# A change to a kernel

A Trainium2 kernel in raw Bass. Each change is traced through the code before it is run; then its result is given, and at the end why.

## The inputs

From the reference program:

~~~python
D_MODEL = 1024
BATCH = 1
SEQ = 1024
DEPTH = 1
GRID_W = 64
N_MEM = 256
HEAD_DIM = 64
NA_HEADS = 8
NA_WIDTH = NA_HEADS * HEAD_DIM
NA_KH = 8
NA_KW = 16
RW_HEADS = 4
RW_WIDTH = RW_HEADS * HEAD_DIM
RW_LORA_W = 64
RW_LORA_A = 64
RW_LORA_G = 128
RW_PROJ = 3 * RW_WIDTH + 2 * RW_LORA_W + 2 * RW_LORA_A + RW_LORA_G
MEM_HEADS = 4
MEM_WIDTH = MEM_HEADS * HEAD_DIM
D_MIX = NA_WIDTH + RW_WIDTH + MEM_WIDTH
P_IN = 3 * NA_WIDTH + RW_PROJ + MEM_WIDTH
MOE_GROUPS = 4
MOE_EXPERTS_PER_GROUP = 4
MOE_EXPERTS = MOE_GROUPS * MOE_EXPERTS_PER_GROUP
MOE_TOP_K = 2
MOE_D_FF = 512
MOE_BLOCK = 128
RMS_EPS = 1e-6
RW_GN_EPS = 64e-5
kernel_name = 'hybrid_natten_rwkv7_hmoe_encoder'
~~~

The reference program's inputs, by name, type and shape:

~~~text
x: float32 [1, 1024, 1024]
mem: float32 [1, 256, 1024]
attn_norm_w: float32 [1, 1024]
w_in: float32 [1, 1024, 2944]
na_q_norm_w: float32 [1, 64]
na_k_norm_w: float32 [1, 64]
na_rpb: float32 [1, 8, 15, 31]
rw_mu_prev: float32 [1, 1152]
rw_mu_next: float32 [1, 1152]
rw_w0: float32 [1, 2, 256]
rw_w2: float32 [1, 2, 64, 256]
rw_a0: float32 [1, 2, 256]
rw_a2: float32 [1, 2, 64, 256]
rw_g2: float32 [1, 128, 256]
rw_k_k: float32 [1, 256]
rw_k_a: float32 [1, 256]
rw_r_k: float32 [1, 4, 64]
rw_ln_w: float32 [1, 256]
rw_ln_b: float32 [1, 256]
mem_norm_w: float32 [1, 1024]
w_mem_kv: float32 [1, 1024, 512]
mem_q_norm_w: float32 [1, 64]
mem_k_norm_w: float32 [1, 64]
w_out: float32 [1, 1024, 1024]
ffn_norm_w: float32 [1, 1024]
moe_w_group: float32 [1, 1024, 4]
moe_b_group: float32 [1, 4]
moe_w_expert: float32 [1, 1024, 16]
moe_b_expert: float32 [1, 16]
moe_w_gate: float32 [1, 16, 1024, 512]
moe_w_up: float32 [1, 16, 1024, 512]
moe_w_down: float32 [1, 16, 512, 1024]
~~~

## The kernel

This version passes the check below. Parts that the changes do not touch are left out, as marked.

~~~python
from contextlib import ExitStack
import math
import concourse.bass as bass
from concourse import mybir
F32 = mybir.dt.float32
I32 = mybir.dt.int32
ALU = mybir.AluOpType
ACT = mybir.ActivationFunctionType
AX = mybir.AxisListType
ds = bass.ds
P = 128
D = 1024
KD = D // P
SEQ = 1024
TT = SEQ // P
NMEM = 256
HD = 64
GRID_W = 64
# ... lines 19 to 23 left out
C_Q, C_K, C_V, C_RW, C_MQ, C_ALL = 0, 4, 8, 12, 21, 23
# ... lines 25 to 31 left out
ROW = 64
# ... lines 33 to 78 left out
SIDE_Q = 8
NQ = GRID_W // SIDE_Q
LEFT, MID, RIGHT = 0, 1, 2
PITCH, PAD = 32, 8
KEY_WIDTH = [KW, KW + SIDE_Q - 1, KW]
def key_rows(R):
    first = window_start(SIDE_Q * R)
    return first, window_start(SIDE_Q * R + SIDE_Q - 1) + KH - first
def column_start(c):
    return min(max(c - KW // 2, 0), GRID_W - KW)
def key_columns(t):
    first = column_start(SIDE_Q * t)
    return first, column_start(SIDE_Q * t + SIDE_Q - 1) + KW - first
def kind(t):
    return LEFT if t == 0 else RIGHT if t == NQ - 1 else MID
def key_count(v, R):
    return key_rows(R)[1] * key_columns((0, 1, NQ - 1)[v])[1]
COLUMN_ORDER = [0, NQ - 1, *range(1, NQ - 1)]
# ... lines 97 to 102 left out
SIDE = 32
def step_chunk(i, d):
    return i if d == 0 else NCH - 1 - i
def bias_background(pool, s, filled):
    neg = s.inp["neg_fill"].rearrange("c d k -> c (d k)")
    n = 0
    for v in (LEFT, MID, RIGHT):
        e = 2 if v == MID else 4
        for R in range(2):
            flat = s.bias_dram[v, R].rearrange("h q n -> (h q) n").rearrange("(b a e) n -> b a (e n)", a=HALF_P, e=e)
# ... lines 113 to 118 left out
def bias_columns(eng, s, v, placed):
    rpb = s.inp["na_rpb"]
    H = 2 * NA_PAIRS
    width, at, skip, run = (KEY_WIDTH[v], 0, KW // 2 - 1, KW) if v == MID else (PITCH, 1, SIDE_Q if v == LEFT else 0, KW + SIDE_Q - 1)
    t = s.bias_columns[MID] if v == MID else s.bias_wide[v]
    dst = bass.AP(t.tensor, at, [[15 * H * width + 1, SIDE_Q], [width, 15 * H], [1, run]])
    src = bass.AP(rpb.tensor, skip, [[0, SIDE_Q], [31, 15 * H], [1, run]])
    eng.dma_start(dst, src).then_inc(placed, 16)
def bias_rows(eng, s, r, placed):
    R = r // SIDE_Q
# ... lines 129 to 131 left out
    for v in (LEFT, MID, RIGHT):
        width = KEY_WIDTH[v]
        n = count * width
        dst = bass.AP(s.bias_dram[v, R].tensor, r % SIDE_Q * SIDE_Q * n + (start - first) * width, [[HALF_P * n, H], [n, SIDE_Q], [1, KH * width]])
        src = bass.AP(s.bias_columns[v].tensor, (start - r + KH - 1) * width, [[15 * width, H], [15 * H * width, SIDE_Q], [1, KH * width]])
# ... lines 137 to 144 left out
MEM_TILES = NMEM // P
# ... lines 146 to 148 left out
def projection(nc, s):
    with ExitStack() as c:
# ... lines 151 to 162 left out
        ps = c.enter_context(nc.psum_tensor("pj_ps", [P, 2, 2, 512], F32))
        ps_n = c.enter_context(nc.psum_tensor("pj_ps_n", [P, SEQ], F32))
        ps_g = c.enter_context(nc.psum_tensor("pj_ps_g", [P, 2, 512], F32))
        loaded = [sem(f"loaded{u}") for u in range(2)]
        bias_filled, stored = s.bias_filled, s.unit_stored
# ... lines 168 to 178 left out
        row_sum, row_std, row_inv, row_normed, row_turned, row_stored = (
            sem("row_" + n) for n in ("sum", "std", "inv", "normed", "turned", "stored"))
# ... lines 181 to 183 left out
        sq, std = s.mixT[:, 0, :], s.mixT[:, 1, :]
        go = s.mixT[:, 2, :]
        dt = s.mixT[:, 3, :].rearrange("p (g j) -> p g j", j=SIDE)
# ... lines 187 to 194 left out
        v_rows = [s.mixT[:, n, :] for n in (3, 2, 0, 1)]
# ... lines 196 to 209 left out
        kv_w = s.mixT[:, 0:4, :].rearrange("p a n -> p (a n)").rearrange("p (k n) -> p k n", k=KD)
# ... lines 211 to 217 left out
        def kk(p):
            return s.mixT[:, 6 + p, :]
# ... lines 220 to 227 left out
        def _(pool):
# ... lines 229 to 231 left out
            for p in range(RW_PAIRS):
                pool.wait_ge(kk_ready, p + 1)
                for d in range(2):
                    pool.wait_ge(taken, (9 if p else 5) + d)
                    if p:
                        pool.wait_ge(round_done, 11 + d)
                        pool.wait_ge(stored[d], 16)
                    pool.tensor_tensor(unit[d][:, :, F_B, :], chunks(kk(p)), chunks(a[d]), ALU.mult).then_inc(b_ready, 1)
                for d in range(2):
# ... lines 241 to 248 left out
                    pool.dma_start(s.p_dram[2 * d + p].rearrange("c p k -> p c k"), unit[d][:, :, :, :].rearrange("p c f t -> p c (f t)"))\
                        .then_inc(stored[d], 16)
            for d in range(2):
                pool.wait_ge(stored[d], 32)
        @block.sync
        def _(sp):
            def through_dram(p, dst):
# ... lines 256 to 258 left out
                if p:
                    sp.wait_ge(stored[0], 32)
# ... lines 261 to 265 left out
            def load_rows(n):
                rows = s.inp["mem"][n * P:(n + 1) * P, :] if n < MEM_TILES else s.inp["x"][(n - MEM_TILES) * P:(n - MEM_TILES + 1) * P, :]
                sp.dma_start(raw[n], rows).then_inc(rows_in[n], 16)
# ... lines 269 to 276 left out
            for t, col in enumerate(ORDER[:PLAIN_TILES]):
# ... lines 278 to 296 left out
                if 4 <= t < 4 + SIDE_Q:
                    for r in (t - 4, t - 4 + SIDE_Q):
# ... lines 299 to 314 left out
        def _(pe):
# ... lines 316 to 340 left out
            def couplings(d, p):
# ... lines 342 to 346 left out
                for ch in range(NCH):
                    q0, q1 = ch % 2 * CHUNK, (ch % 2 + 1) * CHUNK
                    for h in range(2):
                        p0, p1 = h * HD, (h + 1) * HD
                        mm = pe.matmul(ps_g[q0:q1, h, ch // 2 * CHUNK:(ch // 2 + 1) * CHUNK], unit[d][p0:p1, ch, left, :], unit[d][p0:p1, ch, right, :],
                                       start=True, stop=True)
                mm.then_inc(round_done, 1)
            def turn_values(p, part):
                begin()
                for k in range(8):
                    tok = slice((part * 8 + k) * CHUNK, (part * 8 + k + 1) * CHUNK)
                    for h in range(2):
                        p0, p1 = h * HD, (h + 1) * HD
                        mm = pe.matmul(ps_g[p0:p1, h, k * HD:(k + 1) * HD], s.proj[p0:p1, S_V + p, tok], s.ident[p0:p1, p0:p1], start=True, stop=True)
# ... lines 361 to 378 left out
            def item_sums(t):
                n, rows, _ = item(t)
# ... lines 381 to 383 left out
                for q in range(rows.shape[1] // 512):
# ... lines 385 to 460 left out
        def _(act):
# ... lines 462 to 486 left out
            def gate(p):
                act.wait_ge(round_done, 13 + p)
                act.activation(s.mixT[:, 4 + p, :].rearrange("p (a n) -> p a n", a=2), ps_g[:, :, :], ACT.Copy).then_inc(taken, 1)
            def values(p, part):
                act.wait_ge(round_done, (19 if p else 15) + part)
                for h in range(2):
                    p0, p1 = h * HD, (h + 1) * HD
                    o = act.activation(vt[p0:p1, p, part * 8:(part + 1) * 8, :].rearrange("p c v -> p (c v)"), ps_g[p0:p1, h, :], ACT.Copy)
# ... lines 495 to 508 left out
            for m in range(2):
                act.activation(s.mv[:, m, :], ps[:, 1, 1, m * 256:(m + 1) * 256], ACT.Copy).then_inc(values_out, 1)
            for t, col in enumerate(ORDER):
                if item(t) is not None:
                    n, rows, _ = item(t)
                    ln = rows.shape[1]
# ... lines 515 to 520 left out
                    act.activation(sq[:, 0:ln], rows, ACT.Square).then_inc(squared, 1)
# ... lines 522 to 531 left out
                if item(t) is not None:
                    n, rows, _ = item(t)
                    ln = rows.shape[1]
# ... lines 535 to 537 left out
                    last = act.activation(std[:, 0:512], ps_n[:, 0:512], ACT.Sqrt, bias=s.eps, scale=1.0 / HD)
                    if ln > 512:
                        for h in range(2):
                            o, p0 = (1 - h) * HD, h * HD
                            last = act.activation(std[p0:p0 + HD, 512:], ps_n[o:o + HD, 512:], ACT.Sqrt, bias=s.eps[p0:p0 + HD, :], scale=1.0 / HD)
                    last.then_inc(std_ready, 1)
# ... lines 544 to 558 left out
                both = ps[:, t % 2, :, :].rearrange("p a b -> p (a b)")
                if t < RW_TILES:
                    act.wait_ge(prepared, 1)
                    act.activation(s.proj[:, col, :], both, ACT.Copy, scale=keep[:, col - C_RW:col - C_RW + 1]).then_inc(out0, 1)
                else:
# ... lines 564 to 568 left out
                    if col < C_K:
                        for R in range(2):
                            o = act.activation(s.proj[:, col, R * 512:(R + 1) * 512].rearrange("p (t r c) -> p r t c", r=SIDE_Q, c=SIDE_Q),
                                               ps[:, t % 2, R, :].rearrange("p (r t c) -> p r t c", r=SIDE_Q, c=SIDE_Q), ACT.Copy)
                        o.then_inc(plain_out, 1)
                    else:
                        act.activation(v_rows[t - PLAIN_TILES] if t >= PLAIN_TILES else s.proj[:, col, :], both, ACT.Copy).then_inc(plain_out, 1)
# ... lines 576 to 597 left out
        def _(dve):
# ... lines 599 to 612 left out
            def normalise(t):
                n, rows, weight = item(t)
                ln = rows.shape[1]
                dve.wait_ge(std_ready, n + 1)
                then(dve.reciprocal(std[:, 0:ln], std[:, 0:ln]))
                dve.scalar_tensor_tensor(out=rows, in0=rows, scalar=weight, in1=std[:, 0:ln], op0=ALU.mult, op1=ALU.mult).then_inc(normed, 1)
# ... lines 619 to 626 left out
            def cumulate(d, p):
                dve.wait_ge(taken, (7 if p else 1) + d)
                if p:
                    dve.wait_ge(round_done, 11 + d)
                    dve.wait_ge(stored[d], 16)
# ... lines 632 to 655 left out
            def mask(d, p):
# ... lines 657 to 659 left out
                for q in range(4):
                    p0, p1 = q * SIDE, (q + 1) * SIDE
                    out = dt[p0:p1, d * 16:(d + 1) * 16, :].rearrange("p (h k) j -> p h k j", h=2)
                    src = ps_g[p0:p1, :, :].rearrange("p h (k c) -> p h k c", c=CHUNK)[:, :, :, q % 2 * SIDE:(q % 2 + 1) * SIDE]
                    below = s.below[p0:p1, :].unsqueeze(1).unsqueeze(1).to_broadcast([SIDE, 2, 8, SIDE])
# ... lines 665 to 667 left out
            def identity(p):
                flat = ti[p].rearrange("p i j -> p (i j)")
                dve.wait_ge(round_done, 14)
                if p:
                    dve.wait_ge(stored[0], 32)
# ... lines 673 to 675 left out
            def invert_rows(p, rows):
                for i in rows:
                    tm = tmp[:, 0:i * i].rearrange("p (c j) -> p c j", j=i)
                    then(dve.tensor_tensor(tm, am[p][:, i:i + 1, 0:i].to_broadcast([P, i, i]), ti[p][:, 0:i, 0:i], ALU.mult))
                    then(dve.tensor_reduce(ti[p][:, 0:i, i], tm, AX.X, ALU.add))
# ... lines 681 to 688 left out
                dve.tensor_scalar(even[n % 2], raw[n], row_st[:, n, 2:3], None, ALU.mult).then_inc(row_normed, 1)
            def store_rows(n):
                dve.wait_ge(row_turned, n + 1)
                dst, weight = (memT[:, :, n * P:(n + 1) * P], "mem_w") if n < MEM_TILES else (s.hT[:, :, (n - MEM_TILES) * P:(n - MEM_TILES + 1) * P], "attn_w")
                dve.tensor_tensor(dst, turn_ps[n % 2], s.par(weight, KD).unsqueeze(2).to_broadcast([P, KD, P]), ALU.mult).then_inc(row_stored, 1)
            norm_rows(0)
            for n in range(1, NORM_TILES):
                norm_rows(n)
                store_rows(n - 1)
                if n == MEM_TILES + 3:
                    dve.wait_ge(kv_done, 2)
                    for j in range(2):
                        dve.tensor_copy(s.mkT[:, j, :], ps[:, 1, 0, j * NMEM:(j + 1) * NMEM]).then_inc(keys_out, 1)
            store_rows(NORM_TILES - 1)
            dve.tensor_copy(s.key_rows[:, :], s.keys)
            for n, name in enumerate(("naq_w", "mq_w")):
                then(dve.tensor_scalar(qw[:, n:n + 1], s.par(name, 1), HD ** -0.5, None, ALU.mult))
            then(dve.tensor_tensor(keep[:, :], s.par("mu_p", RWC), s.par("mu_n", RWC), ALU.add))
            dve.tensor_scalar(keep[:, :], keep[:, :], -1.0, 1.0, ALU.mult, ALU.add).then_inc(prepared, 1)
            dve.wait_ge(kv_done, 4)
            then(dve.memset(go, 1.0))
            then(dve.memset(chunks(go)[:, :, 0:1], 0.0))
            shifted(0)
            normalise(1)
            shifted(1)
            scale_key(0)
            cumulate(0, 0)
            shifted(2)
            scale_key(1)
            cumulate(1, 0)
            key_direction(0)
            shifted(3)
            key_direction(1)
            shifted(4)
            for d in range(2):
                scale_products(d, 0)
            for d in range(2):
                update_key(d, 0)
            sum_keys(0)
            shifted(5)
            shifted(6)
            shifted(7)
            mask(0, 0)
            cumulate(0, 1)
            mask(1, 0)
            shifted(8)
            cumulate(1, 1)
            identity(0)
            invert_rows(0, range(1, 14))
            normalise(10)
            scale_products(0, 1)
            update_key(0, 1)
            normalise(11)
            scale_products(1, 1)
            update_key(1, 1)
            sum_keys(1)
            normalise(12)
            invert_rows(0, range(14, 19))
            normalise(13)
            invert_rows(0, range(19, 23))
            normalise(14)
            invert_rows(0, range(23, 27))
            normalise(15)
            invert_rows(0, range(27, 30))
            normalise(16)
            invert_rows(0, range(30, 32))
            finish(0)
            mask(0, 1)
            normalise(17)
            mask(1, 1)
            normalise(18)
            identity(1)
            invert_rows(1, range(1, 17))
            normalise(19)
            invert_rows(1, range(17, 32))
            finish(1)
MEMORY_STEPS = [(True, j, t) for j in range(MEM_PAIRS) for t in range(NQ)]
NEAR_STEPS = [(False, j, t) for t in COLUMN_ORDER for j in range(NA_PAIRS)]
STEPS = MEMORY_STEPS + NEAR_STEPS
# ... lines 768 to 773 stand in the diff
        def sb(name, shape):
            return c.enter_context(nc.sbuf_tensor(f"at_{name}", shape, F32))
        def sem(name):
            return c.enter_context(nc.semaphore(f"at_{name}"))
        widest = [key_count(MID, R) for R in range(2)]
        padded = [-(-w // HALF_P) * HALF_P for w in widest]
        tables = [sb(f"table{v}", [P, NA_PAIRS, sum(key_count(v, R) for R in range(2))]) for v in range(3)]
        nothing = sb("nothing", [P, NMEM])
        vring = [*[s.proj[:, C_V + n // 2, n % 2 * 512:(n % 2 + 1) * 512] for n in range(8)], *[sb(f"vring{n}", [P, 512]) for n in range(8, 5 * V_SLOTS)]]
        ssb = [sb(f"ssb{R}", [P, 2, max(widest[R], NMEM)]) for R in range(2)]
        pr_near = [sb(f"pr{R}", [P, 3, padded[R]]) for R in range(2)]
        pr_mem = [sb(f"prm{R}", [P, 3, NMEM]) for R in range(2)]
        ptb = sb("ptb", [P, 2, 2, 320])
        nm = sb("nm", [P, 2, 4])
        rs = sb("rs", [P, 3, 2])
        inv = sb("inv", [P, 2, 2])
        diag = sb("diag", [P, 2, 2, HALF_P])
        spare = sb("spare", [P, 1])
        ps_s = c.enter_context(nc.psum_tensor("at_ps_s", [P, 2, 2, 512], F32))
        ps_t = c.enter_context(nc.psum_tensor("at_ps_t", [P, 2, 512], F32))
        ps_o = c.enter_context(nc.psum_tensor("at_ps_o", [P, 2, 512], F32))
        table_in = [sem(f"table{v}") for v in range(3)]
        nothing_in, near_zeroed = (sem(n) for n in ("nothing_in", "near_zeroed"))
        zeroed, scored, biased, exped, inverted, scaled, turned, pt_ready, summed, stored = (
            sem(n) for n in ("zeroed", "scored", "biased", "exped", "inverted", "scaled", "turned", "pt", "summed", "stored"))
        nc.all_engine_barrier()
        block = c.enter_context(nc.Block())
        N = len(STEPS)
        Z = 6
        def slot(R, h):
            return h if R == 0 else 1 - h
        def keys_of(k, R):
            mem, j, t = STEPS[k]
            return NMEM if mem else key_count(kind(t), R)
        def pieces(k, R):
            return -(-keys_of(k, R) // HALF_P)
        def pr(k, R):
            return (pr_mem if STEPS[k][0] else pr_near)[R]
        def near(k):
            return k - len(MEMORY_STEPS)
        def values(i):
            return [n for n, (t, R, a) in enumerate(V_TILES) if t == COLUMN_ORDER[i]]
        def landed(i):
            return 16 * sum(len(values(m)) for m in range(i % V_SLOTS, i + 1, V_SLOTS))
        @block.sync
        def _(sp):
            for i in range(2):
                load_products(sp, s, i)
            sp.wait_ge(s.ring_zeroed, 1)
            for i in range(2):
                load_inverses(sp, s, i)
            n = 0
            for v in (LEFT, RIGHT, MID):
                at = 0
                for R in range(2):
                    keys = key_count(v, R)
                    src = s.bias_dram[v, R].rearrange("(j a) q n -> a q j n", a=2)
                    for h in range(2):
                        p0 = slot(R, h) * HALF_P
                        sp.wait_ge(scored, TABLE_STEPS[n])
                        n += 1
                        sp.dma_start(tables[v][p0:p0 + HALF_P, :, at:at + keys], src[h]).then_inc(table_in[v], 16)
                    at += keys
        @block.gpsimd
        def _(pool):
            pool.memset(nothing[:, :], 0.0).then_inc(nothing_in, 1)
            pool.memset(s.ring[:, :, :, :], 0.0).then_inc(s.ring_zeroed, 1)
            for R in range(2):
                pool.memset(pr_near[R][:, :, :], 0.0).then_inc(near_zeroed, 1)
            pool.wait_ge(s.values_stored, 64)
            for i, t in enumerate(COLUMN_ORDER):
                for m, n in enumerate(values(i)):
                    rows = P if m < 4 else HALF_P
                    if i < V_SLOTS:
                        pool.wait_ge(summed, 1 + 4 * i + m)
                    else:
                        pool.wait_ge(summed, len(MEMORY_STEPS) + (i - V_SLOTS + 1) * NA_PAIRS + min(m, NA_PAIRS - 1))
                    pool.indirect_dma_start(out=vring[i % V_SLOTS * 5 + m][0:rows, :], out_offset=None, in_=s.v_dram,
                                            in_offset=bass.IndirectOffsetOnAxis(ap=s.key_rows[0:rows, n:n + 1], axis=0)).then_inc(s.v_in[i % V_SLOTS], 16)
            pool.wait_ge(scored, len(MEMORY_STEPS))
            for i in range(2):
                load_exchanged(pool, s, i)
                fill_identity(pool, s, i)
        @block.tensor
        def _(pe):
            def scores(k):
                mem, j, t = STEPS[k]
                if k >= 2:
                    pe.wait_ge(biased, 2 * (k - 1))
                for R in range(2):
                    n = keys_of(k, R)
                    r0, nr = key_rows(R)
                    c0, width = key_columns(t)
                    for h in range(2):
                        p0, p1 = h * HALF_P, (h + 1) * HALF_P
                        o0 = slot(R, h) * HALF_P
                        rows = R if not mem or h == 0 else 1 - R
                        q = s.proj[p0:p1, (C_MQ if mem else C_Q) + j, (rows * NQ + t) * HALF_P:(rows * NQ + t + 1) * HALF_P]
                        if mem:
                            mm = pe.matmul(ps_s[o0:o0 + HALF_P, k % 2, R, 0:n], q, s.mkT[p0:p1, j, :], start=True, stop=True)
                        else:
                            grid = s.proj[p0:p1, C_K + j, :].rearrange("p (r c) -> p r c", c=GRID_W)
                            mm = pe.matmul(ps_s[o0:o0 + HALF_P, k % 2, R, 0:n].rearrange("p (r c) -> p r c", c=width), q,
                                           grid[:, r0:r0 + nr, c0:c0 + width], start=True, stop=True)
                mm.then_inc(scored, 1)
            def turn(k):
                pe.wait_ge(scaled, k + 1)
                pe.wait_ge(pt_ready, k) if k else pe.wait_ge(zeroed, 2)
                for R in range(2):
                    for a in range(pieces(k, R)):
                        o0 = a % 2 * HALF_P
                        for b in range(2):
                            p0, p1 = b * HALF_P, (b + 1) * HALF_P
                            mm = pe.matmul(ps_t[o0:o0 + HALF_P, b, BASE[R] + a // 2 * HALF_P:BASE[R] + (a // 2 + 1) * HALF_P],
                                           pr(k, R)[p0:p1, k % 3, a * HALF_P:(a + 1) * HALF_P], diag[p0:p1, k % 2, R, :], start=True, stop=True)
                mm.then_inc(turned, 1)
            def weigh(k):
                mem, j, t = STEPS[k]
                pe.wait_ge(pt_ready, k + 1)
                if k >= 2:
                    pe.wait_ge(stored, k - 1)
                i = near(k) // NA_PAIRS
                if not mem and near(k) % NA_PAIRS == 0:
# ... lines 897 to 922 stand in the diff
                if x < N:
                    scores(x)
                if 2 <= x < N + 2:
                    turn(x - 2)
                if x >= 3:
                    weigh(x - 3)
        @block.vector
        def _(dve):
            for b in range(2):
                dve.memset(ps_t[:, b, 0:320], 0.0).then_inc(zeroed, 1)
            dve.wait_ge(nothing_in, 1)
            def bias(k):
                mem, j, t = STEPS[k]
                if not mem and near(k) % NA_PAIRS == 0 and kind(t) != kind(COLUMN_ORDER[max(near(k) // NA_PAIRS - 1, 0)]) or near(k) == 0:
                    dve.wait_ge(table_in[kind(t)], 64)
                at = 0
                for R in range(2):
                    n = keys_of(k, R)
                    dve.wait_ge(scored, k + 1)
                    if k >= 2:
                        dve.wait_ge(exped, 2 * (k - 2) + R + 1)
                    table = nothing[:, :] if mem else tables[kind(t)][:, j, at:at + n]
                    dve.memset(nm[:, k % 2, 2 + R:3 + R], 0.0)
                    dve.tensor_tensor_reduce(ssb[R][:, k % 2, 0:n], ps_s[:, k % 2, R, 0:n], table, -1.0, 3.0e38,
                                             ALU.add, ALU.min, nm[:, k % 2, R:R + 1]).then_inc(biased, 1)
                    at += n
            def scale(k):
                dve.wait_ge(exped, 2 * k + 2)
                dve.reciprocal(inv[:, k % 2, :], rs[:, k % 3, :]).then_inc(inverted, 1)
                dve.wait_ge(inverted, k + 1)
                if k >= 2:
                    dve.wait_ge(turned, k - 1)
                dve.tensor_tensor(diag[:, k % 2, :, :], s.fold.unsqueeze(1).to_broadcast([P, 2, HALF_P]),
                                  inv[:, k % 2, :].unsqueeze(2).to_broadcast([P, 2, HALF_P]), ALU.mult).then_inc(scaled, 1)
# ... lines 957 to 968 stand in the diff
                if 1 <= x <= N:
                    scale(x - 1)
                if x >= 4:
                    store(x - 4)
        @block.scalar
        def _(act):
            for x in range(N + 2):
                if x < N:
                    for R in range(2):
                        act.wait_ge(biased, 2 * x + R + 1)
                        if x >= 3 and R == 0:
                            act.wait_ge(turned, x - 2)
                        if x == len(MEMORY_STEPS):
                            act.wait_ge(near_zeroed, R + 1)
                        n = keys_of(x, R)
                        act.activation(pr(x, R)[:, x % 3, 0:n], ssb[R][:, x % 2, 0:n], ACT.Exp, bias=nm[:, x % 2, R:R + 1], scale=-1.0,
                                       accum_out=rs[:, x % 3, R:R + 1]).then_inc(exped, 1)
                if x >= 2:
                    k = x - 2
                    act.wait_ge(turned, k + 1)
                    if k >= 2:
                        act.wait_ge(summed, k - 1)
                    cols = BASE[1] + -(-pieces(k, 1) // 2) * HALF_P
                    act.activation(ptb[:, k % 2, :, 0:cols], ps_t[:, :, 0:cols], ACT.Copy).then_inc(pt_ready, 1)
def factors(s, i, d, h, first):
    row = 4 * CHUNK
    return bass.AP(s.p_dram.tensor, ((2 * d * NCH + step_chunk(i, d)) * P + h * HD) * row + first * CHUNK,
                   [[row, HD if first else P], [NCH * P * row, 2], [1, 3 * CHUNK]])
def load_products(sp, s, i):
    for d in range(2):
        straight = s.units[i % 3][:, 2 * d:2 * d + 2, 0:3, :].rearrange("p n f t -> p n (f t)")
        sp.dma_start(straight, factors(s, i, d, 0, 0)).then_inc(s.unit_in[i % 3], 16)
def load_exchanged(pool, s, i):
    for d in range(2):
        for h in range(2):
            exchanged = s.exchanged[i % 3][(1 - h) * HD:(2 - h) * HD, 2 * d:2 * d + 2, 1:4, :].rearrange("p n f t -> p n (f t)")
            pool.dma_start(exchanged, factors(s, i, d, h, 1)).then_inc(s.exchanged_in[i % 3], 16)
def load_inverses(sp, s, i):
    for q, (h, half) in enumerate(HALVES):
        for d in range(2):
            matrix = ((d * 2 + h) * NCH + step_chunk(i, d)) * 2 + half
            src = bass.AP(s.t_dram.tensor, matrix * SIDE * SIDE, [[SIDE, SIDE], [P * SIDE * SIDE, 2], [1, SIDE]])
            sp.dma_start(s.ring[q * SIDE:(q + 1) * SIDE, i % 4, 2 * d:2 * d + 2, half * SIDE:(half + 1) * SIDE], src).then_inc(s.ring_in[i % 4], 16)
def fill_identity(pool, s, i):
    for block in (s.units[i][:, :, 3, :], s.exchanged[i][:, :, 0, :]):
        pool.tensor_copy(block, s.fold.unsqueeze(1).to_broadcast([P, len(UNITS), CHUNK])).then_inc(s.identity_in, 1)
HEADS = [(0, HD), (HD, P)]
def scan(nc, s):
    NU = len(UNITS)
    with ExitStack() as c:
        def sb(name, shape):
            return c.enter_context(nc.sbuf_tensor("sc_" + name, shape, F32))
        def sem(name):
            return c.enter_context(nc.semaphore("sc_" + name))
        vt = s.proj[:, S_K:S_K + 2, :].rearrange("p n (c v) -> p n c v", v=HD)
        yb = s.proj[:, 0:2, :].rearrange("p n t -> p (n t)").rearrange("p (c n v) -> p c n v", n=RW_PAIRS, v=HD)
        room = s.wd[0].rearrange("p k n -> p (k n)")
        lm = room[:, 0:12 * NU * HD].rearrange("p (b n f v) -> p b n f v", b=2, n=NU, f=6)
        room = s.wd[1].rearrange("p k n -> p (k n)")
        wu, st, stp, sq = (room[:, a * HD:b * HD] for a, b in ((0, 4 * NU), (4 * NU, 5 * NU), (5 * NU, 6 * NU), (6 * NU, 6 * NU + 4 * RW_PAIRS)))
        wu = wu.rearrange("p (n f v) -> p n f v", n=NU, f=4)
        st, stp = (t.rearrange("p (n v) -> p n v", n=NU) for t in (st, stp))
        sq = s.sq = sq.rearrange("p (b a n v) -> p b a n v", b=2, a=2, n=RW_PAIRS)
        moment = s.moment
        ps = c.enter_context(nc.psum_tensor("sc_ps", [P, 2 * NU, 512], F32))
        MADE = 3 * CHUNK
        W, FIRST, LOW, U, Y, STATE = (HD * n for n in range(6))
        prods, masked, pre_scaled = (sem(n) for n in ("products", "masked", "pre_scaled"))
        w_sum, w_out, first_sum, first_out, low_sum, low_out, u_sum, u_out, y_sum, y_out, s_out = (
            sem(n) for n in ("w_sum", "w_out", "first_sum", "first_out", "low_sum", "low_out", "u_sum", "u_out", "y_sum", "y_out", "s_out"))
        y_summed, y_centred, y_squared, y_spread, y_rooted, y_inverted, y_scaled = (
            sem("y_" + n) for n in ("summed", "centred", "squared", "spread", "rooted", "inverted", "scaled"))
        def final_y(i):
            return yb[:, NCH - 1 - i:i + 1:2 * i + 1 - NCH, :, :]
        def made(n):
            bank = NU + 2 * (n % 2)
            return ps[:, bank:bank + 2, n // 2 * MADE:(n // 2 + 1) * MADE]
        nc.all_engine_barrier()
        block = c.enter_context(nc.Block())
        @block.sync
        def _(sp):
            def load_piece(n):
                if n < 2 * len(ATTENTION):
                    k, half = ATTENTION[n // 2], slice(n % 2 * 512, n % 2 * 512 + 512)
                    sp.dma_start(s.w_out[:, k, half], s.inp["w_out"][k * P:(k + 1) * P, half]).then_inc(s.w_out_in, 16)
            for i in range(2, NCH):
# ... lines 1055 to 1069 left out
        def _(pe):
            def products(i, n):
# ... lines 1072 to 1079 left out
                for p0, p1 in HEADS:
                    pe.matmul(made(n)[p0:p1, 0, :].rearrange("p (f t) -> p f t", f=3), straight[p0:p1, n, 0, :], straight[p0:p1, n, 1:4, :], start=True, stop=True)
                for h, (p0, p1) in enumerate(HEADS):
                    q0, q1 = HEADS[1 - h]
                    mm = pe.matmul(made(n)[p0:p1, 1, :].rearrange("p (f t) -> p f t", f=3), exchanged[q0:q1, n, 3, :], exchanged[q0:q1, n, 0:3, :], start=True, stop=True)
# ... lines 1085 to 1087 left out
            for i in range(NCH):
                f, t_inv, b = s.units[i % 3], s.ring[:, i % 4], i % 2
                for n, (d, p) in enumerate(UNITS):
# ... lines 1091 to 1095 left out
                    for p0, p1 in HEADS:
                        pe.matmul(ps[p0:p1, n, W:W + HD], f[p0:p1, n, 1, :], st[p0:p1, n, :], start=True, stop=False)
                    for p0, p1 in HEADS:
                        mm = pe.matmul(ps[p0:p1, n, W:W + HD], lm[p0:p1, b, n, 4, :], vt[p0:p1, p, ch, :], start=False, stop=True)
# ... lines 1100 to 1103 left out
                for n in range(NU):
                    at = i * NU + n
                    pe.wait_ge(w_out, at + 1)
                    for p0, p1 in HEADS:
                        mm = pe.matmul(ps[p0:p1, n, FIRST:FIRST + HD], t_inv[p0:p1, n, :], wu[p0:p1, n, 0, :], start=True, stop=True)
# ... lines 1109 to 1111 left out
                for n in range(NU):
                    at = i * NU + n
                    pe.wait_ge(first_out, at + 1)
                    for p0, p1 in HEADS:
                        mm = pe.matmul(ps[p0:p1, n, LOW:LOW + HD], lm[p0:p1, b, n, 0, :], wu[p0:p1, n, 1, :], start=True, stop=True)
# ... lines 1117 to 1119 left out
                for n in range(NU):
                    at = i * NU + n
                    pe.wait_ge(low_out, at + 1)
                    for p0, p1 in HEADS:
                        mm = pe.matmul(ps[p0:p1, n, U:U + HD], t_inv[p0:p1, n, :], wu[p0:p1, n, 2, :], start=True, stop=True)
# ... lines 1125 to 1127 left out
                for n, (d, p) in enumerate(UNITS):
                    at, ch = i * NU + n, step_chunk(i, d)
                    pe.wait_ge(u_out, at + 1)
                    for m, right in enumerate((wu[:, n, 3, :], vt[:, p, ch, :])):
                        for p0, p1 in HEADS:
                            pe.matmul(ps[p0:p1, n, STATE:STATE + HD], lm[p0:p1, b, n, 2 + m, :], right[p0:p1, :], start=(m == 0), stop=(m == 1))
                    for m, (left, right) in enumerate(((f[:, n, 2, :], st[:, n, :]), (lm[:, b, n, 1, :], wu[:, n, 3, :]), (lm[:, b, n, 5, :], vt[:, p, ch, :]))):
                        for p0, p1 in HEADS:
                            mm = pe.matmul(ps[p0:p1, n, Y:Y + HD], left[p0:p1, :], right[p0:p1, :], start=(m == 0), stop=(m == 2))
                    mm.then_inc(y_sum, 1)
        @block.vector
        def _(dve):
# ... lines 1140 to 1146 left out
            def centre(i):
# ... lines 1148 to 1151 left out
                dve.tensor_reduce(moment[:, i % 3, MEAN], final_y(i), AX.X, ALU.add).then_inc(y_summed, 1)
# ... lines 1153 to 1156 left out
            def spread(i):
# ... lines 1158 to 1161 left out
                dve.tensor_reduce(moment[:, i % 3, VAR], sq[:, i % 2], AX.X, ALU.add).then_inc(y_spread, 1)
# ... lines 1163 to 1239 left out
def out_products(pe, s, t, half, chunks):
    for k in chunks:
        mm = pe.matmul(s.ps_out[:, t % 2, half * 512:(half + 1) * 512], s.mixT[:, k, t * P:(t + 1) * P],
                       s.w_out[:, k, half * 512:(half + 1) * 512], start=(k == ATTENTION[0]), stop=(k == RWKV[-1]))
    return mm
def rwkv_out(nc, s):
    with ExitStack() as c:
# ... lines 1247 to 1250 left out
        turned, stored, bonus, with_v, joined = (sem(n) for n in ("turned", "stored", "bonus", "with_v", "joined"))
# ... lines 1252 to 1265 left out
        def _(pe):
            def turn(p):
                for i in range(NCH):
                    for p0, p1 in HEADS:
                        mm = pe.matmul(pair_ps[p][p0:p1, i * CHUNK:(i + 1) * CHUNK], yb[p0:p1, i, p, :], s.fold[p0:p1, :], start=True, stop=True)
                mm.then_inc(turned, 1)
            def bonus_sums(p):
                pe.wait_ge(stored, p + 1)
# ... lines 1274 to 1287 left out
        def _(act):
# ... lines 1289 to 1293 left out
            for p in range(RW_PAIRS):
                act.wait_ge(turned, p + 1)
                act.activation(yt[:, p, :], pair_ps[p][:, :], ACT.Identity, scale=s.par("ln_w", 2)[:, p:p + 1], bias=s.par("ln_b", 2)[:, p:p + 1]).then_inc(stored, 1)
        @block.vector
        def _(dve):
# ... lines 1299 to 1302 left out
            dve.tensor_reduce(s.moment[:, LAST % 3, MEAN], final_y(LAST), AX.X, ALU.add).then_inc(summed, 1)
# ... lines 1304 to 1307 left out
            dve.tensor_reduce(s.moment[:, (LAST - 1) % 3, VAR], s.sq[:, (LAST - 1) % 2], AX.X, ALU.add).then_inc(spread, 1)
            scale(LAST - 2, 1)
            dve.wait_ge(squared, 1)
            dve.tensor_reduce(s.moment[:, LAST % 3, VAR], s.sq[:, LAST % 2], AX.X, ALU.add).then_inc(spread, 1)
# ... lines 1312 to 1316 left out
            for p in range(RW_PAIRS):
# ... lines 1318 to 1321 left out
                dve.wait_ge(stored, p + 1)
                dve.tensor_tensor(yt[:, p, :], yt[:, p, :], v, ALU.add).then_inc(joined, 1)
                dve.wait_ge(joined, p + 1)
                dve.tensor_tensor(s.mixT[:, 4 + p, :], yt[:, p, :], s.mixT[:, 4 + p, :], ALU.mult)
# ... lines 1326 to 1331 left out
def router_tensors(nc, c):
# ... lines 1333 to 1336 left out
    t.update(br=sb("br", [P, NG + NE]), st=sb("st", [P, 2, 4]), lg=sb("lg", [P, TT, NG + NE]), t44=sb("t44", [P, 2, 4, 4]),
             eoh=sb("eoh", [P, 2, 2, 4]), both=sb("both", [P, 2, NE]), rank=sb("rank", [P, 2, NE]), t16=sb("t16", [P, 2, 2, NE]),
             unused=sb("unused", [P, 16, ENTRY], I32), entry=sb("entry", [P, TT, 2, ENTRY], I32), wt=sb("wt", [P, 2, TT]),
             slot=sb("slot", [P, 2, TT], I32))
    return t
def out_projection_router(nc, s):
    with ExitStack() as c:
# ... lines 1344 to 1355 left out
        t4, t4b, goh, sel, t44, eoh, both, rank, t16 = (s.op[n] for n in ("t4", "t4b", "goh", "sel", "t44", "eoh", "both", "rank", "t16"))
        unused, entry, wt, slot = (s.op[n] for n in ("unused", "entry", "wt", "slot"))
# ... lines 1358 to 1404 left out
        def _(pool):
            pool.wait_ge(cleared, 16)
            pool.wait_ge(tok_ready, 1)
            for g in range(PAIRS):
                pool.wait_ge(placed, g + 1)
                for t in (2 * g, 2 * g + 1):
                    for k in range(2):
                        pool.indirect_dma_start(out=s.tok_dram, out_offset=bass.IndirectOffsetOnAxis(ap=slot[:, k, t:t + 1], axis=0),
                                                in_=entry[:, t, k, :], in_offset=None).then_inc(scattered, 16)
        @block.tensor
        def _(pe):
            def ranks(g):
                pe.wait_ge(stacked, g + 1)
                flat = both[:, :, :].rearrange("p t e -> p (t e)")
# ... lines 1419 to 1479 left out
        def _(dve):
# ... lines 1481 to 1488 left out
            def first_max(vals, peak, onehot):
                link(dve.tensor_reduce(peak, vals, AX.X, ALU.max))
# ... lines 1491 to 1493 left out
                link(dve.tensor_reduce(gmin[:, :], t4[:, :, :], AX.X, ALU.min))
                link(dve.tensor_tensor(onehot, b3(gmin[:, :].unsqueeze(2), [P, 2, 4]), b3(iota4.unsqueeze(1), [P, 2, 4]), ALU.is_equal))
            def choose(g):
                two = slice(2 * g, 2 * g + 2)
# ... lines 1498 to 1502 left out
                link(dve.tensor_reduce(sel[:, :, :], t44[:, :, :, :], AX.X, ALU.add))
# ... lines 1504 to 1511 left out
                dve.tensor_tensor(both[:, :, :], oh[:, 0, :, :], oh[:, 1, :, :], ALU.add).then_inc(stacked, 1)
                link(dve.tensor_tensor(t16[:, :, :, :], oh, b3(iota16.unsqueeze(1).unsqueeze(1), [P, 2, 2, NE]), ALU.mult))
                link(dve.tensor_reduce(s.chosen[:, :, two], t16[:, :, :, :], AX.X, ALU.add))
            def weigh(g):
                two = slice(2 * g, 2 * g + 2)
                dve.wait_ge(group_exp, g + 1)
                link(dve.tensor_reduce(den[:, :], t4b[:, :, :], AX.X, ALU.add))
# ... lines 1519 to 1525 left out
            def place(g):
                two = slice(2 * g, 2 * g + 2)
# ... lines 1528 to 1532 left out
                link(dve.tensor_reduce(s.rank[:, :, two], t16[:, :, :, :], AX.X, ALU.add))
# ... lines 1534 to 1540 left out
                dve.tensor_copy(slot[:, :, two], slotf[:, :, two]).then_inc(placed, 1)
                link(dve.tensor_tensor(s.count[:, :], pl[:, 1, 3 * NE:4 * NE], s.count[:, :], ALU.add))
            def order_places():
# ... lines 1544 to 1548 left out
                link(dve.tensor_reduce(low[:, :].rearrange("p (g e) -> p g e", g=NG), t64[:, :, :, :], AX.X, ALU.add))
# ... lines 1550 to 1552 left out
                link(dve.tensor_reduce(high[:, :], t256[:, :, :], AX.X, ALU.add))
# ... lines 1554 to 1559 left out
            def order_lists():
                link(dve.tensor_tensor(t256[:, :, :], b3(low[:, :].unsqueeze(1), [P, NE, NE]), b3(iota16.unsqueeze(2), [P, NE, NE]), ALU.is_equal))
                link(dve.tensor_tensor(t256[:, :, :], t256[:, :, :], b3(iota16.unsqueeze(1), [P, NE, NE]), ALU.mult))
                link(dve.tensor_reduce(orderf[:, 0, :], t256[:, :, :], AX.X, ALU.add))
# ... lines 1564 to 1597 left out
            def norm(t, part):
# ... lines 1599 to 1603 left out
                k = slice(HALF_K[part][0], HALF_K[part][-1] + 1)
# ... lines 1605 to 1610 left out
            def copy_first(half):
                dve.wait_ge(gathered, half + 1)
                k = slice(HALF_K[half][0], HALF_K[half][-1] + 1)
# ... lines 1614 to 1652 left out
        def _(act):
# ... lines 1654 to 1667 left out
            def copy(q):
                if q >= 2:
                    act.wait_ge(logits, q - 1)
                for part in range(2):
                    act.wait_ge(turned, 2 * q + part + 1)
                    k = slice(HALF_K[part][0], HALF_K[part][-1] + 1)
# ... lines 1674 to 1685 left out
def expert_loads(s, e, g, u, turned="e (p k) f -> e p k f"):
    def load(dst, name, layout, done):
        rows = s.inp[name].rearrange(layout, p=P)
        rows = rows[e:e + 1] if isinstance(e, int) else rows[ds(e, 1)]
        return lambda eng: eng.dma_start(dst, rows.rearrange("o p k f -> p (o k) f")).then_inc(done, 16)
# ... lines 1691 to 1695 left out
def experts(nc, s):
    with ExitStack() as c:
# ... lines 1698 to 1729 left out
        py = c.enter_context(nc.psum_tensor("ex_py", [P, 2, 512], F32))
# ... lines 1731 to 1743 left out
        rows = s.out.rearrange("o t n -> (o t) n")
# ... lines 1745 to 1783 left out
        def _(pool):
# ... lines 1785 to 1799 left out
            def read_rows(e):
# ... lines 1801 to 1809 left out
                pool.indirect_dma_start(out=acc[:, e % 2, :], out_offset=None, in_=rows,
                                        in_offset=bass.IndirectOffsetOnAxis(ap=s.idx[:, e, ROW_WRITE:ROW_WRITE + 1], axis=0),
                                        bounds_check=SEQ - 1, oob_is_err=False).then_inc(s.row_in[e % 2], 16)
            def write_rows(e):
                pool.wait_ge(summed, e + 1)
                pool.indirect_dma_start(out=rows, out_offset=bass.IndirectOffsetOnAxis(ap=s.idx[:, e, ROW_WRITE:ROW_WRITE + 1], axis=0),
# ... lines 1816 to 1840 left out
            def read_room(q):
                u = q % 2
                table, at, n, last = room_table(q)
                if q >= 2:
                    pool.wait_ge(summed_o, q - 1)
                pool.indirect_dma_start(out=acc_o[:, u, 0:n], out_offset=None, in_=table,
                                        in_offset=bass.IndirectOffsetOnAxis(ap=at, axis=0),
                                        bounds_check=last, oob_is_err=False).then_inc(s.half_in[u], 16)
            def write_room(q):
                table, at, n, last = room_table(q)
                pool.wait_ge(summed_o, q + 1)
                pool.indirect_dma_start(out=table, out_offset=bass.IndirectOffsetOnAxis(ap=at, axis=0),
                                        in_=yo[:, 0:n], in_offset=None, bounds_check=last, oob_is_err=False).then_inc(s.row_written_o[q % 2], 16)
# ... lines 1854 to 1938 left out
        def _(pe):
# ... lines 1940 to 2003 left out
            def down_rows(out, w):
                for j in range(KF):
                    rows = hoT[:, j % 2 * P + j // 2 * ROW:j % 2 * P + (j // 2 + 1) * ROW]
                    for q in range(COLS):
                        mm = pe.matmul(out[q * ROW:(q + 1) * ROW, :], rows, w[:, j, q * 512:(q + 1) * 512],
# ... lines 2009 to 2147 left out
        def _(dve):
# ... lines 2149 to 2167 left out
            def overflow_blocks():
                link(dve.tensor_tensor(ovn[:, :], s.count[:, :], s.held[:, :], ALU.subtract))
                link(dve.tensor_tensor(over[:, :, :], b3(ovn[:, :].unsqueeze(2), [P, NE, OVERS]), b3(s.limits.unsqueeze(1), [P, NE, OVERS]), ALU.is_gt))
                link(dve.tensor_reduce(ovn[:, :], over[:, :, :], AX.X, ALU.add))
# ... lines 2172 to 2174 left out
            def overflow_rows():
                turns = reach[:, :, :].rearrange("p b e -> p (b e)")
                for u in range(2):
                    link(dve.tensor_scalar(turns[:, 0:TURNED], s.iota[:, 0:TURNED], 2.0, u - 1.0, ALU.mult, ALU.add))
                    link(dve.tensor_tensor(turns[:, 0:TURNED], b3(ends[:, NE - 1:NE], [P, TURNED]), turns[:, 0:TURNED], ALU.is_gt))
                    link(dve.tensor_reduce(be[:, u:u + 1], turns[:, 0:TURNED], AX.X, ALU.add))
                link(dve.tensor_copy(s.blk[:, 2 * NOV + 1:2 * NOV + 3], be[:, 0:2]))
                link(dve.tensor_tensor(reach[:, :, :], b3(ends[:, :].unsqueeze(1), [P, NOV, NE]), b3(s.iota[:, 0:NOV].unsqueeze(2), [P, NOV, NE]), ALU.is_le))
                link(dve.tensor_reduce(be[:, :], reach[:, :, :], AX.X, ALU.add))
                link(dve.tensor_tensor(reach[:, :, :], reach[:, :, :], b3(ends[:, :].unsqueeze(1), [P, NOV, NE]), ALU.mult))
                link(dve.tensor_reduce(first[:, :], reach[:, :, :], AX.X, ALU.max))
# ... lines 2186 to 2191 left out
                link(dve.tensor_reduce(held_of[:, :], reach[:, :, :], AX.X, ALU.add))
# ... lines 2193 to 2255 left out
def hybrid_layer(nc, inp, consts, params, out):
# ... lines 2257 to 2260 left out
    s.bias_dram = {(v, R): dram(f"bias_{v}{R}", (2 * NA_PAIRS, HALF_P, key_count(v, R))) for v in range(3) for R in range(2)}
    s.bias_columns = [dram(f"bias_columns{v}", (SIDE_Q * 2 * NA_PAIRS * 15, KEY_WIDTH[v])) for v in range(3)]
    s.bias_wide = {v: dram(f"bias_wide{v}", (SIDE_Q * 2 * NA_PAIRS * 15, PITCH)) for v in (LEFT, RIGHT)}
# ... lines 2264 to 2277 left out
    s.ident, s.pair_ones, s.ones, s.before, s.fold = (const(n) for n in ("ident", "pair_ones", "ones", "before", "fold"))
# ... lines 2279 to 2281 left out
    with top:
        s.bias_filled = top.enter_context(nc.semaphore("bias_filled"))
# ... lines 2284 to 2294 left out
        s.v_in = [top.enter_context(nc.semaphore(f"v_in{u}")) for u in range(V_SLOTS)]
        s.unit_stored = [top.enter_context(nc.semaphore(f"unit_stored{d}")) for d in range(2)]
        s.mixT = top.enter_context(nc.sbuf_tensor("mixT", [P, KD, SEQ], F32))
        s.proj = top.enter_context(nc.sbuf_tensor("proj", [P, C_ALL, SEQ], F32))
# ... lines 2299 to 2302 left out
        with ExitStack() as c_mem:
            s.mkT = c_mem.enter_context(nc.sbuf_tensor("mkT", [P, 2, NMEM], F32))
            s.mv = c_mem.enter_context(nc.sbuf_tensor("mv", [P, 2, 256], F32))
            s.key_rows = c_mem.enter_context(nc.sbuf_tensor("key_rows", [P, VCOLS], I32))
# ... lines 2307 to 2314 left out
        s.rank = top.enter_context(nc.sbuf_tensor("rank", [P, 2, TT], F32))
# ... lines 2316 to 2321 left out
        s.wg = [weights(s.proj[:, 14:18, :]), weights(s.mixT[:, 0:4, :]), weights(s.proj[:, 6:10, :])]
        s.wu = [weights(s.proj[:, 18:22, :]), weights(s.mixT[:, 4:8, :]), weights(s.proj[:, 10:14, :])]
# ... lines 2324 to 2347 left out
def constants(np):
# ... lines 2349 to 2362 left out
    for name, before in (("f", lambda a, b: a < b), ("b", lambda a, b: a > b)):
# ... lines 2364 to 2371 left out
    for n, (t, R, a) in enumerate(V_TILES):
        r0, rows = key_rows(R)
        c0, width = key_columns(t)
        k = np.minimum(np.arange(a * P, (a + 1) * P), rows * width - 1)
# ... lines 2376 to 2380 left out
def kernel(**inputs):
# ... lines 2382 to 2386 left out
    def cols(name, reps=1):
        a = _np.asarray(inputs[name]).reshape(-1)
        return _np.concatenate([a] * reps).reshape(-1, P).T
    params = _np.concatenate([
        cols('attn_norm_w'), cols('mem_norm_w'), cols('na_q_norm_w', 2), cols('na_k_norm_w', 2), cols('mem_q_norm_w', 2),
        cols('mem_k_norm_w', 2), cols('rw_mu_prev'), cols('rw_mu_next'), cols('rw_w0'), cols('rw_a0'), cols('rw_k_k'),
        cols('rw_k_a'), cols('rw_r_k'), cols('rw_ln_w'), cols('rw_ln_b'), cols('ffn_norm_w')], axis=1)
# ... lines 2394 to 2408 left out
~~~

## The check

Each version is built for the chip and then run in the instruction-level simulator with its race detector on. The run must end, and the outputs must be finite and agree with the reference within bounds. A version can fail by a data race, a semaphore race, a deadlock, NaN or inf, wrong values, a read of memory that it has not written, or a refusal by the build. The simulator fills memory that was never written with NaN and refuses most reads of bytes that still belong to an earlier tile.

## Change 1, to the kernel above

~~~diff
--- before.py
+++ after.py
@@ -768,6 +768,7 @@
 V_SLOTS = 3
 HALF_P = P // 2
 BASE = [0, 2 * HALF_P]
+QUARTERS = [(0, 0), (1, 1), (0, 1), (1, 0)]
 TABLE_STEPS = [1, 3, 5, 7, 9, 11, 13, 15, 17, 18, 19, 20]
 def attention(nc, s):
     with ExitStack() as c:
@@ -897,26 +898,27 @@
                     pe.wait_ge(s.v_in[i % V_SLOTS], landed(i))
                 if mem:
                     for a in range(NMEM // P):
-                        for h in range(2):
+                        for h, b in QUARTERS:
                             at, step = (0, BASE[1] + 320) if h == 0 else (BASE[1], 320 - BASE[1])
-                            both = ptb[:, k % 2, :, :].rearrange("p s c -> p (s c)")[:, at + a * HALF_P:]
+                            both = ptb[b * HALF_P:(b + 1) * HALF_P, k % 2, :, :].rearrange("p s c -> p (s c)")[:, at + a * HALF_P:]
                             both = bass.AP(both.tensor, both.offset, [both.ap[0], [step, 2], [1, HALF_P]])
-                            mm = pe.matmul(ps_o[h * HD:(h + 1) * HD, k % 2, 0:P].rearrange("p (R q) -> p R q", R=2), s.mv[:, a, (2 * j + h) * HD:(2 * j + h + 1) * HD],
+                            mm = pe.matmul(ps_o[h * HD:(h + 1) * HD, b, k % 2 * P:(k % 2 + 1) * P].rearrange("p (R q) -> p R q", R=2),
+                                           s.mv[b * HALF_P:(b + 1) * HALF_P, a, (2 * j + h) * HD:(2 * j + h + 1) * HD],
                                            both, start=(a == 0), stop=(a == NMEM // P - 1))
                     mm.then_inc(summed, 1)
                     return
                 m = 0
                 for R in range(2):
                     n = pieces(k, R)
-                    last = -(-n // 2)
-                    for a in range(last):
-                        rows = P if 2 * a + 2 <= n else HALF_P
-                        for h in range(2):
-                            cols = slice((2 * j + h) * HD, (2 * j + h + 1) * HD)
-                            v = vring[i % V_SLOTS * 5 + m][0:rows, cols]
-                            mm = pe.matmul(ps_o[h * HD:(h + 1) * HD, k % 2, R * HALF_P:(R + 1) * HALF_P], v,
-                                           ptb[0:rows, k % 2, slot(R, h), BASE[R] + a * HALF_P:BASE[R] + (a + 1) * HALF_P],
-                                           start=(a == 0), stop=(a == last - 1))
+                    for a in range(-(-n // 2)):
+                        for h, b in QUARTERS:
+                            if 2 * a + b >= n:
+                                continue
+                            p0, p1 = b * HALF_P, (b + 1) * HALF_P
+                            v = vring[i % V_SLOTS * 5 + m][p0:p1, (2 * j + h) * HD:(2 * j + h + 1) * HD]
+                            mm = pe.matmul(ps_o[h * HD:(h + 1) * HD, b, k % 2 * P + R * HALF_P:k % 2 * P + (R + 1) * HALF_P], v,
+                                           ptb[p0:p1, k % 2, slot(R, h), BASE[R] + a * HALF_P:BASE[R] + (a + 1) * HALF_P],
+                                           start=(a == 0), stop=(2 * a + b + 2 >= n))
                         m += 1
                 mm.then_inc(summed, 1)
             for x in range(N + 3):
@@ -957,12 +959,13 @@
             def store(k):
                 mem, j, t = STEPS[k]
                 dve.wait_ge(summed, k + 1)
+                both = ps_o[:, :, k % 2 * P:(k % 2 + 1) * P]
                 if mem:
                     out = s.mixT[:, 6 + j, :].rearrange("p (R t q) -> p R t q", R=2, t=NQ)[:, :, t, :]
-                    dve.tensor_copy(out, ps_o[:, k % 2, 0:P].rearrange("p (R q) -> p R q", R=2)).then_inc(stored, 1)
+                    dve.tensor_reduce(out, both.rearrange("p b (R q) -> p R q b", R=2), AX.X, ALU.add).then_inc(stored, 1)
                 else:
-                    grid = s.mixT[:, j, :].rearrange("p (R r t c) -> p R r t c", R=2, r=SIDE_Q, t=NQ)[:, :, :, t, :]
-                    dve.tensor_copy(grid, ps_o[:, k % 2, 0:P].rearrange("p (R r c) -> p R r c", R=2, r=SIDE_Q)).then_inc(stored, 1)
+                    grid = s.mixT[:, j, :].rearrange("p (r t c) -> p r t c", t=NQ, c=SIDE_Q)[:, :, t, :]
+                    dve.tensor_reduce(grid, both.rearrange("p b (r c) -> p r c b", c=SIDE_Q), AX.X, ALU.add).then_inc(stored, 1)
             for x in range(N + 4):
                 if x < N:
                     bias(x)
~~~

### Trace

1. The diff, hunk by hunk.
 - Hunk 1 adds `QUARTERS`, four (h, b) pairs: head h, key half b.
 - Hunk 2, memory branch of `weigh`: each 128-row matmul becomes two 64-row ones on partitions `b * HALF_P`. The output moves from `ps_o[h rows, k % 2, 0:P]` to `ps_o[h rows, b, k % 2 * P : ...]`.
 - Hunk 2, near branch: the same split. A missing half is skipped by `2 * a + b >= n`, and `stop` is recomputed.
 - Hunk 3, `store`: `tensor_copy` becomes `tensor_reduce` over b, reading both banks at columns of parity k % 2, and `grid` is viewed as (r t c). The semaphores `summed`, `stored` and `pt_ready` keep their lines.

2. Do near pieces cover every key? On 16 grid rows with KH = 8 the windows give 11 rows for R = 0 and 12 for R = 1; columns are 16 wide at the edges, 23 in the middle. This takes `window_start`, whose line is left out, as centred and clipped. Counts are 176, 192, 253 and 276, so pieces are 3, 3, 4 and 5. For n = 3, a = 0 runs both halves and a = 1 runs b = 0 only; b = 0 stops at a = 1 (2+0+2 >= 3) and b = 1 at a = 0 (0+1+2 >= 3). For n = 5, b = 0 runs a = 0, 1, 2 and b = 1 runs a = 0, 1, stopping at 2+1+2 >= 5. Each group has one start and one stop, and both banks are written for every R.

3. Is any unloaded value row read? The pool loads `rows = P if m < 4 else HALF_P`. With 4 and 5 pieces m runs 0 to 4, and m = 4 is a = 2 of R = 1, where b = 1 means piece 5 >= 5 and is skipped. So only rows 0:64 of tile 4 are read. Closed by the `continue`.

4. Is the memory operand still right? `both` is sliced at `b * HALF_P`, and the rebuilt AP keeps `both.offset` and `both.ap[0]`, so it covers 64 partitions. For h = 0 and a = 1 the largest column is 64 + 448 + 63 = 575, under 640. `s.mv` takes the same partitions. Stationary and moving operands agree on the contraction rows.

5. Can accumulation bits be lost? The Trainium skill says `first_mm` clears a bank across the written quadrants, bits and not data. Group (h, b) has bank b and the two quadrants of head h to itself. In the memory branch one group of 128 columns spans a = 0, 1. In the near branch R = 1's start comes after R = 0's stop, so nothing open is cleared; the previous step's columns keep their data. The groups close correctly.

6. Do two TensorE writes from different row tiles meet in one bank? Row tile b always writes bank b: (0,0) goes to bank 0, (1,1) and (0,1) to bank 1, (1,0) to bank 0. The row tiles never share a bank, in this step or the next.

7. Does `store` produce the same layout? The near column is R * 64 + r * 8 + c, which equals (R*8 + r) * 8 + c, so 16 rows of 8. `mixT` splits as 16 * 8 * 8 = 1024. The reduction reads one PSUM tensor input with b innermost and writes fp32 SBUF. For memory, R and q map as before. The arithmetic stands.

8. Does anything order PE writes of step k+1 against the vector read of step k? Before, steps alternated banks through `k % 2`; now both use banks 0 and 1, with columns 0:128 or 128:256. The wait in `weigh` is `if k >= 2: pe.wait_ge(stored, k - 1)`. For weigh(3) this is stored >= 2, so store(0) and store(1) are done, but store(2) is not required. store(2) waits `summed` >= 3, which weigh(2) supplies. Columns differ: store(2) reads 0:128 and weigh(3) writes 128:256, so no bytes overlap. Banks and all four quadrants are the same.

9. Could other waits order that pair? PE at x = 6 runs scores(6), turn(4), weigh(3). scores(6) waits biased >= 10, meaning bias(0) to bias(4). turn(4) waits scaled >= 5 (scale(4)) and pt_ready >= 4. weigh(3) waits pt_ready >= 4 and stored >= 2. The vector queue at x = 6 runs bias(6), scale(5), store(2). scale(4) is from x = 5, ahead of store(2), so no PE wait reaches store(2).
 In the other direction, bias(6) waits scored >= 7, which scores(6) gives before weigh(3). scale(5) waits exped >= 12 and turned >= 4, that is turn(3) from x = 5. None needs summed >= 4. Thus weigh(3) and store(2) are free to run together.

10. Other trips. For k = 0, weigh(1) has no `stored` wait at all, and store(0) needs only summed >= 1, so the pair is already loose on the first trip. At the end, weigh(N-1) waits stored >= N-2, which leaves store(N-2) loose. The pattern holds for every adjacent pair, across the memory-to-near boundary too.

11. Does disjointness of columns excuse it? The Trainium skill's PSUM page says a TensorE write and a VectorE access to one bank and quadrant at the same time raise `PSUM_COLLISION`, including at disjoint columns, and that the hardware neither arbitrates nor stalls. It asks for guarding by bank and quadrant. Here quadrants 0 to 3 of both banks are written by weigh(k+1) and read by store(k), with no semaphore between.

12. Do other PSUM buffers of this block change? `ps_s` and `ps_t` keep their code; `ps_t` is held by pt_ready before the next turn. Only `ps_o` lost its alternation.

13. Weighing. Coverage, layout, flags, operands and row-tile banks hold. No wait is circular, since the semaphore counts are unchanged. The first fault to expect is the unordered PE write and vector read in the banks of `ps_o`, present from weigh(1) against store(0). It should be reported as a bank conflict; the remaining doubt is whether disjoint columns are reported.

Verdict before the run: it fails with a data race (chance of passing: 14 in 100).

### Result

The version failed with a data race.

~~~text
PsumBankConflict: PSUM bank conflict (core 0): DVE READ(at_ps_o) and the earlier PE WRITE(at_ps_o) both use PSUM bank 6, partitions 0-31, and nothing orders them: the earlier instruction is PE instruction #819 and engine DVE is only synchronized with PE instructions through #798.
Prior Instruction I-2297 :  PE Matmult out=[dt.float32@at_ps_o_set+128:[[1024, 64], [1, 128]]] in=[dt.float32@at_ptb_set+704:[[1280, 64], [448, 2], [1, 64]], dt.float32@mv_set+256:[[512, 64], [1, 64]]] start_tensor_calc=False stop_tensor_calc=True tile_size=(64, 64) tile_position=(0, 0) 
Current Instruction I-4142 : DVE TensorReduce wait:S[at_summed]>=1 out=[dt.float32@mixT_set+6144:[[8192, 128], [512, 2], [1, 64]]] in=[dt.float32@at_ps_o_set:[[1024, 128], [1, 128], [512, 2]]] op=AluOpType.add axis=AxisListType.X  update:S[at_stored]++1
~~~

## Trying a fix

Steps 8 to 10 found it: `weigh(1)` (PE #819, `ps_o` column 128, bank 6) against `store(0)`, which waits only `at_summed` >= 1. `ps_s`, `ps_t` and `ps_o` fill all eight banks, so `weigh(k)` must wait for `stored` >= k, from k = 1.

~~~diff
--- before.py
+++ after.py
@@ -892,6 +892,6 @@
                 mem, j, t = STEPS[k]
                 pe.wait_ge(pt_ready, k + 1)
-                if k >= 2:
-                    pe.wait_ge(stored, k - 1)
+                if k:
+                    pe.wait_ge(stored, k)
                 i = near(k) // NA_PAIRS
                 if not mem and near(k) % NA_PAIRS == 0:
~~~

`weigh(k)` now starts after `store(k - 1)`, so no write meets that read in either bank. The added risk is a circular wait. In the same trip `store(k - 1)` follows `bias(k + 3)` and `scale(k + 2)`; these need `scores(k + 3)` and `turn(k)`, both ahead of `weigh(k)` on the tensor queue, and the exponentials need neither. The split and the reduction hold by steps 2 to 7. A hidden fault in left-out lines remains possible. Chance of passing: 92 in 100.

The patched version passed the check.

The run confirms that `pe.wait_ge(stored, k)` closes the fault without a circular wait; the patched version was not run on a chip. It cures the fault, since each `weigh(k)` now follows `store(k - 1)`, which reads the same banks. It gives up the overlap of those two; the key halves, `QUARTERS` and the reducing `store` stay.

## Why change 1 failed

The deciding rule is in the message and in the Trainium skill's PSUM page: guard by bank and quadrant, not by address. Before the change `ps_o[..., k % 2, ...]` gave adjacent steps different banks, so a wait for the store two steps back was enough.

A chip would be at risk too: that page records `PSUM_COLLISION` and wrong reads for a TensorE write meeting a VectorE read, disjoint columns included. This kernel was not run on one.

The trace in hindsight. The forecast was right, and by the real cause. Steps 8 to 10 decided it: step 8 quoted the `stored` wait against the lost bank alternation, step 9 found no indirect order, and step 10 named the first loose pair. Recounted: biased >= 10, exped >= 12, turned >= 4, pieces 3, 3, 4 and 5, and column 575 all hold.

Step 2 rested on the left-out `window_start` and said so. The failing run settles the doubt of step 13: disjoint columns are reported. The pass of the patched version agrees with the coverage, flags and layout of steps 2 to 7, since its values came within bounds.

To carry over. When a PSUM bank index changes from step parity to something else, recheck every wait that relied on the alternation: where adjacent steps now share a bank and quadrant, a wait two steps back no longer separates a TensorE write from the VectorE read of the previous step, even at disjoint columns.
